# A change to a kernel

A Trainium2 kernel in raw Bass. Each change is traced through the code before it is run; then its result is given, and at the end why.

## The inputs

From the reference program:

~~~python
D_MODEL = 1024
BATCH = 1
SEQ = 1024
DEPTH = 1
DEC_BATCH = 8
DEC_SEQ = 4
PAST_LEN = 8192
PAGE_SIZE = 128
EPS = 1e-6
R_WIDTH = D_MODEL
R_HEAD = 64
R_HEADS = R_WIDTH // R_HEAD
R_DECAY_LORA = 64
R_AAA_LORA = 64
R_GATE_LORA = 128
R_COLS = 3 * R_WIDTH + R_DECAY_LORA + R_AAA_LORA + R_GATE_LORA
R_LN_EPS = 64e-5
S5_WIDTH = D_MODEL
S5_GROUP = 16
S5_GROUPS = S5_WIDTH // S5_GROUP
S5_STATE = 64
M_WIDTH = 2 * D_MODEL
M_HEAD = 64
M_HEADS = M_WIDTH // M_HEAD
M_GROUPS = 4
M_HPG = M_HEADS // M_GROUPS
M_STATE = 128
M_CONV = 4
M_CONV_DIM = M_WIDTH + 2 * M_GROUPS * M_STATE
SSD_CHUNK = 128
MEM_LEN = 256
XA_HEADS = 4
XA_HEAD_DIM = D_MODEL // XA_HEADS
D_FF = 4 * D_MODEL
N_BRANCH = 3
IN_SIZES = (N_BRANCH * D_MODEL, R_COLS, S5_WIDTH, M_WIDTH, M_CONV_DIM, M_HEADS)
IN_COLS = sum(IN_SIZES)
kernel_name = 'hybrid_rwkv7_s5_ssd_memxattn_step'
~~~

The reference program's inputs, by name, type and shape:

~~~text
x_prompt: float32 [1, 1024, 1024]
x_sample: float32 [8, 4, 1024]
cache_mem_k: float32 [1, 8, 256, 4, 256]
cache_mem_v: float32 [1, 8, 256, 4, 256]
state_rwkv: float32 [1, 8, 16, 64, 64]
state_rwkv_shift: float32 [1, 8, 3328]
state_s5_re: float32 [1, 8, 64, 64]
state_s5_im: float32 [1, 8, 64, 64]
state_conv: float32 [1, 8, 3, 3072]
state_ssm: float32 [1, 8, 32, 64, 128]
mem_prompt: float32 [1, 256, 1024]
norm_mix_pre: float32 [1, 1024]
norm_mix_post: float32 [1, 1024]
norm_xa_pre: float32 [1, 1024]
norm_xa_post: float32 [1, 1024]
norm_mlp_pre: float32 [1, 1024]
norm_mlp_post: float32 [1, 1024]
norm_mem: float32 [1, 1024]
w_in: float32 [1, 1024, 12576]
w_out: float32 [1, 1024, 1024]
rwkv_mu: float32 [1, 3328]
rwkv_w0: float32 [1, 1024]
rwkv_w2: float32 [1, 64, 1024]
rwkv_a0: float32 [1, 1024]
rwkv_a2: float32 [1, 64, 1024]
rwkv_g2: float32 [1, 128, 1024]
rwkv_k_k: float32 [1, 1024]
rwkv_k_a: float32 [1, 1024]
rwkv_r_k: float32 [1, 16, 64]
rwkv_ln_w: float32 [1, 1024]
rwkv_ln_b: float32 [1, 1024]
w_out_rwkv: float32 [1, 1024, 1024]
s5_a_re: float32 [1, 64, 64]
s5_a_im: float32 [1, 64, 64]
s5_log_dt: float32 [1, 64]
s5_b_re: float32 [1, 64, 64, 16]
s5_b_im: float32 [1, 64, 64, 16]
s5_c_re: float32 [1, 64, 16, 64]
s5_c_im: float32 [1, 64, 16, 64]
s5_d: float32 [1, 1024]
s5_w_glu: float32 [1, 1024, 1024]
w_out_s5: float32 [1, 1024, 1024]
m_conv_w: float32 [1, 4, 3072]
m_conv_b: float32 [1, 3072]
m_dt_bias: float32 [1, 32]
m_a_log: float32 [1, 32]
m_d: float32 [1, 32]
m_norm: float32 [1, 2048]
w_out_mamba: float32 [1, 2048, 1024]
xa_wq: float32 [1, 1024, 1024]
xa_wk: float32 [1, 1024, 1024]
xa_wv: float32 [1, 1024, 1024]
xa_wo: float32 [1, 1024, 1024]
mlp_w1: float32 [1, 1024, 4096]
mlp_w2: float32 [1, 4096, 1024]
~~~

## The kernel

This version passes the check below. Parts that the changes do not touch are left out, as marked.

~~~python
from contextlib import ExitStack
import concourse.bass as bass
from concourse import mybir
F32 = mybir.dt.float32
F32R = mybir.dt.float32r
I32 = mybir.dt.int32
ACT = mybir.ActivationFunctionType
ALU = mybir.AluOpType
AX = mybir.AxisListType
P = 128
D = 1024
KD = D // P
# ... lines 13 to 51 left out
    def __init__(self, k, ctx, name, tiles=KD):
# ... lines 53 to 98 left out
    while any(t is not None for t in due):
# ... lines 100 to 110 left out
        S = lambda n: k.keep(f"pw_{n}")
# ... lines 112 to 122 left out
        self.first, self.last, self.pace = self.edges[part], self.edges[part + 1], pace
        return self
    def at(self, b, c=0.0):
# ... lines 126 to 224 left out
        S = lambda n: k.sem(f"s5u_{n}")
# ... lines 226 to 305 left out
        S = lambda n: k.sem(f"s5p_{n}")
        self.rows_in, self.b_in, self.c_in, self.stated, self.d_in = S("rows_in"), S("b_in"), S("c_in"), S("states_in"), S("d_in")
        self.turned, self.turned_off, self.reduced, self.sines, self.spread = S("turned"), S("turned_off"), S("reduced"), S("sines"), S("spread")
        def sb(name, shape):
            return ctx.enter_context(k.nc.sbuf_tensor(f"s5p_{name}", shape, F32))
# ... lines 311 to 470 left out
        self.k, self.v, self.nc, self.at = k, v, k.nc, at
        S = lambda n: k.sem(f"s5w_{n}")
# ... lines 473 to 511 left out
        k, v, nc, bank = self.k, self.v, self.nc, self.k.bank[5]
# ... lines 513 to 535 left out
        v, bank, activation = self.v, self.k.bank[5], self.nc.scalar.activation
# ... lines 537 to 560 left out
class S5Scan:
    def __init__(self, k, v, at):
        self.k, self.v, self.nc, self.at = k, v, k.nc, at
        S = lambda n: k.sem(f"s5s_{n}")
        (self.sam_in, self.u_turned, self.s_turned, self.u_off, self.s_off, self.driven, self.s_driven, self.drive_off, self.s_drive_off, self.ys_done, self.ys_off,
         self.scanned, self.y_done, self.y_off) = (S(n) for n in ("sam_in", "u_turned", "s_turned", "u_off", "s_off", "driven", "s_driven", "drive_off", "s_drive_off",
# ... lines 567 to 571 left out
    def sync(self, sp):
        k, v = self.k, self.v
        for z in range(ZS):
# ... lines 575 to 578 left out
            sp.dma_start(v.U[:, s, :], k.u_dram[:, z, :]).then_inc(self.u_in[s], 16)
# ... lines 580 to 598 left out
    def tensor(self, pe, weights):
        k, v, nc, bank = self.k, self.v, self.nc, self.k.bank
        for z in range(ZS):
            s, q0 = z % 2, z * QP
            uT, ca, wb, toep = v.uT, v.ca[:, s], v.wb[:, s], v.toep[:, s]
            for i in range(2):
# ... lines 605 to 609 left out
                for j in range(4):
                    g = 4 * i + j
                    last = nc.tensor.transpose(bank[i][:, j * P:(j + 1) * P], v.U[:, s, g * P:(g + 1) * P], k.ident[:, :])
# ... lines 613 to 615 left out
            if z:
                pe.wait_ge(self.s_off, z)
# ... lines 618 to 622 left out
            pe.wait_ge(self.u_off, 2 * (z + 1))
            pe.wait_ge(self.s_off, z + 1)
# ... lines 625 to 665 left out
            for i in range(2):
                yield self.at(z, 0.62 + 0.05 * i)
                pe.wait_ge(self.y_off, 2 * (z + 1))
                for j in range(4):
                    t = 4 * i + j
                    last = nc.tensor.transpose(bank[i][:, j * P:(j + 1) * P], v.U[:, s, t * P:(t + 1) * P], k.ident[:, :])
# ... lines 672 to 686 left out
    def scalar(self, act):
        v, bank, activation = self.v, self.k.bank, self.nc.scalar.activation
        for z in range(ZS):
            s = z % 2
            for i in range(2):
# ... lines 692 to 695 left out
                activation(v.uT[:, 4 * i:4 * i + 4, 0:P], bank[i][:, :].rearrange("p (g n) -> p g n", g=4), ACT.Copy).then_inc(self.u_off, 1)
            yield self.at(z, 0.07)
            act.wait_ge(self.s_turned, z + 1)
            activation(v.uT[:, :, P:144], bank[4][:, 0:P].rearrange("p (g n) -> p g n", g=ZG), ACT.Copy).then_inc(self.s_off, 1)
# ... lines 700 to 707 left out
            for i in range(2):
                yield self.at(z, 0.53 + 0.05 * i)
                act.wait_ge(self.y_done, 2 * z + i + 1)
                activation(v.U[:, s, :].rearrange("b (t q h c) -> b t q h c", t=Q5, h=2, c=GC)[:, :, :, i, :],
# ... lines 712 to 762 left out
    def vector(self, dve):
        k, v, nc, tt, bank = self.k, self.v, self.nc, self.nc.vector.tensor_tensor, self.k.bank
        A, B, G, c, s = v.A, v.B, v.G, v.rc[:, :, :], v.rs[:, :, :]
        er, ei = [bank[2 + ri][:, :].rearrange("p (q n) -> p q n", q=QP) for ri in range(2)]
        for z in range(ZS):
# ... lines 768 to 775 left out
            tt(G[:, 0], A[:, :, :], B[:, :, :], ALU.add)
# ... lines 777 to 781 left out
            tt(G[:, 1], A[:, :, :], B[:, :, :], ALU.subtract)
            for ri in range(2):
                yield self.at(z, 0.23 + 0.02 * ri)
                dve.drain()
                for q in range(QP):
                    nc.vector.tensor_tensor_scan(out=G[:, ri, q, :], data0=v.mag8[:, q0 + q:q0 + q + 1].broadcast_to([P, P]), data1=G[:, ri, q, :], initial=0.0,
# ... lines 788 to 790 left out
            tt(A[:, :, :], G[:, 0], c, ALU.mult)
            tt(B[:, :, :], G[:, 1], s, ALU.mult)
# ... lines 793 to 798 left out
            tt(A[:, :, :], G[:, 0], s, ALU.mult)
            tt(B[:, :, :], G[:, 1], c, ALU.mult)
# ... lines 801 to 810 left out
            for ri, (x, y, o) in enumerate(((hr, hi, ALU.subtract), (hi, hr, ALU.add))):
# ... lines 812 to 815 left out
                dve.wait_ge(self.s_off, z + 1)
# ... lines 817 to 833 left out
def project_and_s5(k, pair, columns):
    nc = k.nc
    v = Kernel()
    with ExitStack() as ctx:
        def sb(name, shape):
            return ctx.enter_context(nc.sbuf_tensor(f"s5_{name}", shape, F32))
# ... lines 840 to 859 left out
        v.U, v.uT, v.rc, v.rs, v.G = sb("U", [P, 2, ZG * P]), sb("uT", [P, ZG, 144]), sb("rc", [P, QP, P]), sb("rs", [P, QP, P]), sb("G", [P, 2, QP, P])
        v.A, v.B, v.ta_, v.tb_ = sb("A", [P, QP, P]), sb("B", [P, QP, P]), sb("ta", [P, QP * 64]), sb("tb", [P, QP * 64])
        v.ab, v.tmp, v.ca, v.wb = sb("ab", [P, 2, QP, 8, GC]), sb("tmp", [P, QP, 9, GC]), sb("ca", [P, 2, 2, QP, 9, GC]), sb("wb", [P, 2, 2, QP, P])
        v.yr, v.pw2, v.sa, v.sb = sb("yr", [NB, TS, P]), sb("pw2", [P, 4, QP]), sb("sa", [P, NB, QP]), sb("sb", [P, NB, QP])
        period = 78.0
        at = lambda z, part: (0.65 + z + part) * period
# ... lines 866 to 886 left out
RC = 64
RN = SEQ // RC
KAPPA = 0.6065306597126334
BATCH = 4
class RwkvMasks:
    def __init__(self, k, v, room):
        self.k, self.v, self.nc = k, v, k.nc
        self.within, self.cross, self.strict = [room[:, i * P:(i + 1) * P] for i in range(3)]
        self.ones_made, self.kept = k.sem("rm_ones"), k.sem("rm_kept")
    def vector(self, dve):
        nc, v, k = self.nc, self.v, self.k
        yield 0
        for t in (self.within, self.cross, self.strict, v.reset[:, :]):
            nc.vector.memset(t, 1.0)
        dve.drain()
        nc.vector.memset(v.reset[:, 0:RW:RC], 0.0)
        nc.vector.memset(v.ex[:, :, 0:1], 1.0)
        dve.drain().then_inc(self.ones_made, 1)
        nc.vector.tensor_scalar(v.rest[:, 0:24], k.col["rwkv_mu"][:, 0:24], -1.0, 1.0, ALU.mult, ALU.add)
        nc.vector.tensor_scalar(v.rest[:, 24:32], k.col["rwkv_k_a"], -1.0, 1.0, ALU.mult, ALU.add)
        for h in HEADS:
            nc.vector.tensor_copy(v.eye[h, :], k.ident[h, h])
            nc.vector.tensor_copy(v.ones[h, :], k.ones64[h, h])
            nc.vector.scalar_tensor_tensor(out=v.centre[h, :], in0=k.ones64[h, h], scalar=-1.0 / 64, in1=k.ident[h, h], op0=ALU.mult, op1=ALU.add)
            nc.vector.tensor_copy(v.m_a[h, RC:2 * RC], k.upper[h, h])
            nc.vector.tensor_copy(v.m_k[h, RC:2 * RC], k.upper[h, h])
        yield 12
        dve.wait_ge(self.kept, 1)
        for h in HEADS:
            nc.vector.tensor_copy(v.m_a[h, 0:RC], self.within[h, h])
            nc.vector.tensor_copy(v.m_k[h, 0:RC], self.strict[h, h])
            nc.vector.tensor_copy(v.m_cross[h, :], self.cross[h, h])
        dve.drain()
    def pool(self, pool):
        def keep(at, pattern, base, mult):
            pool.affine_select(out=at, in_=at, compare_op=ALU.is_ge, fill=0.0, base=base, pattern=pattern, channel_multiplier=mult)
            return pool.drain()
        def blocks(t):
            return t.rearrange("p (a c) -> p a c", c=16)
        yield 1
        pool.wait_ge(self.ones_made, 1)
        keep(blocks(self.within), [[-16, 8], [0, 16]], 0, 1)
        keep(blocks(self.within), [[16, 8], [0, 16]], 15, -1)
        keep(self.within, [[1, P]], -1, -1)
        keep(blocks(self.cross), [[16, 8], [0, 16]], -1, -1)
        keep(self.strict, [[1, P]], -1, -1).then_inc(self.kept, 1)
class RwkvLora:
    def __init__(self, k, v, raw, d):
        self.k, self.v, self.nc, self.raw, self.d = k, v, k.nc, raw, d
        self.in_, self.mixed = [k.sem(f"rl_in{i}") for i in range(2)], k.sem("rl_mixed")
    def sync(self, sp):
        yield 0
        for i in range(2):
            sp.dma_start(self.raw[:, i, 1:1 + SEQ], self.k.proj[(24 + i) * P:(25 + i) * P, 0:SEQ]).then_inc(self.in_[i], 16)
    def vector(self, dve):
        nc, v, raw, d = self.nc, self.v, self.raw, self.d
        yield 10
        nc.vector.memset(raw[:, :, 0:1], 0.0)
        for i in range(2):
            dve.wait_ge(self.in_[i], 16)
            dve.drain()
            nc.vector.tensor_tensor(d[:, i, :], raw[:, i, 0:SEQ], raw[:, i, 1:1 + SEQ], ALU.subtract)
            dve.drain()
            mu = self.k.col["rwkv_mu"][:, 24 + i:25 + i]
            nc.vector.scalar_tensor_tensor(out=v.lora[:, i, :], in0=d[:, i, :], scalar=mu, in1=raw[:, i, 1:1 + SEQ], op0=ALU.mult, op1=ALU.add).then_inc(self.mixed, 1)
    def scalar(self, act):
        v, nc = self.v, self.nc
        yield 11
        act.wait_ge(self.mixed, 1)
        nc.scalar.activation(v.lora[0:64, 0, :], v.lora[0:64, 0, :], ACT.Tanh)
        act.wait_ge(self.mixed, 2)
        nc.scalar.activation(v.lora[:, 1, :], v.lora[:, 1, :], ACT.Sigmoid)
RW = RC * 8
ROUNDS = 2 * RP
# ... lines 961 to 967 stand in the diff
    return r * EACH[who] + sum(who in w for _, w in INVERSION[:s + 1])
def heads(mm, out, weights, x, **flags):
    mm(out[0:64, :], weights[0:64, :], x[0:64, :], **flags)
    return mm(out[64:128, :], weights[64:128, :], x[64:128, :], **flags)
def swapped(mm, out, weights, x, **flags):
    mm(out[64:128, :], weights[0:64, :], x[0:64, :], **flags)
    return mm(out[0:64, :], weights[64:128, :], x[64:128, :], **flags)
class Prepare:
    def __init__(self, k, v):
        self.k, self.v, self.nc = k, v, k.nc
        S = lambda n: k.sem(f"rp_{n}")
        self.in_, self.lw, self.w_sig, self.la, self.a_ready, self.mixed, self.k_sq, self.k_sum = (
            S("in"), S("lw"), S("w_sig"), S("la"), S("a_ready"), S("mixed"), S("k_sq"), S("k_sum"))
        self.zeroed, self.scaled, self.a_scaled = S("zeroed"), S("scaled"), S("a_scaled")
        self.k_rs, self.cum, self.decays, self.bon, self.bon_sum, self.bon_off, self.mats = (
            S("k_rs"), S("cum"), S("decays"), S("bon"), S("bon_sum"), S("bon_off"), S("mats"))
    def sync(self, sp, r):
        if r >= ROUNDS:
            return
        if r >= 1:
            sp.wait_ge(self.mixed, 3 * r)
        j, n = divmod(r, 2)
        for i in range(3):
            row = (i * 8 + j) * P
            if n == 0:
                sp.dma_start(self.v.raw[:, i, 1:1 + RW], self.k.proj[row:row + P, 0:RW]).then_inc(self.in_, 16)
            else:
                sp.dma_start(self.v.raw[:, i, :], self.k.proj[row:row + P, RW - 1:2 * RW]).then_inc(self.in_, 16)
    def tensor(self, pe, r, slot, gated):
        if not 0 <= r < ROUNDS:
            return
        k, v, bank = self.k, self.v, self.k.bank[7]
        j, n = divmod(r, 2)
        at, T = slice(n * RW, (n + 1) * RW), v.T
        if slot == 0:
            if r >= 1:
                pe.wait_ge(self.bon_off, r)
            if r >= 4:
                pe.wait_ge(gated, r - 3)
            for h in range(2):
                last = self.nc.tensor.matmul(bank[HEADS[h], :], v.w2a2[0:64, j * P + 64 * h:j * P + 64 * h + 64], v.lora[0:64, 0, at], start=True, stop=True)
            last.then_inc(self.lw, 1)
        elif slot == 2:
            pe.wait_ge(self.w_sig, r + 1)
            for h in range(2):
                last = self.nc.tensor.matmul(bank[HEADS[h], :], v.w2a2[64:128, j * P + 64 * h:j * P + 64 * h + 64], v.lora[64:128, 0, at], start=True, stop=True)
            last.then_inc(self.la, 1)
        elif slot == 6:
            pe.wait_ge(self.a_ready, r + 1)
            pe.wait_ge(self.k_sq, r + 1)
            heads(self.nc.tensor.matmul, bank, v.ones, T[5], start=True, stop=True).then_inc(self.k_sum, 1)
        elif slot == 12:
            pe.wait_ge(self.k_rs, r + 1)
            pe.wait_ge(self.bon, r + 1)
            heads(self.nc.tensor.matmul, bank, v.ones, T[6], start=True, stop=True).then_inc(self.bon_sum, 1)
    def scalar(self, act, r, slot):
        if not 0 <= r < ROUNDS:
            return
        k, v, bank, activation = self.k, self.v, self.k.bank[7], self.nc.scalar.activation
        j, T = r // 2, v.T
        if slot < 3:
            i = (1, 0, 2)[slot]
            if slot == 0:
                if r >= 1:
                    act.wait_ge(self.mats, r)
                act.wait_ge(self.in_, 48 * (r + 1))
                act.wait_ge(self.zeroed, r // 2 + 1)
            activation((T[1], T[6], T[7])[i], v.raw[:, i, 0:RW], ACT.Copy, scale=k.col["rwkv_mu"][:, i * 8 + j:i * 8 + j + 1]).then_inc(self.scaled, 1)
# ... lines 1036 to 1058 left out
    def vector(self, dve, r, slot, read):
# ... lines 1060 to 1065 left out
        D, V = (T[5], T[6], T[7]), v.V[:, x, :, :].rearrange("p c t -> p (c t)")
# ... lines 1067 to 1069 left out
        elif slot in (3, 4, 5):
            i = (1, 0, 2)[slot - 3]
            dve.wait_ge(self.scaled, 3 * r + slot - 2)
            if i == 2 and r >= 3:
                dve.wait_ge(read, 8 * (r - 2))
            stt(out=V if i == 2 else pm[:, i, :], in0=raw[:, i, 1:1 + RW], scalar=v.rest[:, i * 8 + j:i * 8 + j + 1], in1=(T[1], D[1], D[2])[i],
# ... lines 1076 to 1083 left out
            dve.wait_ge(self.a_scaled, r + 1)
            stt(out=T[7], in0=T[7], scalar=v.rest[:, 24 + j:25 + j], in1=pm[:, 1, :], op0=ALU.add, op1=ALU.mult)
        elif slot == 10:
            dve.drain()
            stt(out=T[6], in0=pm[:, 0, :], scalar=col["rwkv_r_k"][:, j:j + 1], in1=T[7], op0=ALU.mult, op1=ALU.mult).then_inc(self.bon, 1)
        elif slot == 11:
            dve.wait_ge(self.k_rs, r + 1)
            dve.wait_ge(self.decays, r + 1)
            stt(out=T[1], in0=pm[:, 1, :], scalar=col["rwkv_k_k"][:, j:j + 1], in1=T[5], op0=ALU.mult, op1=ALU.mult)
        elif slot == 12:
            tt(T[2], T[2], T[4], ALU.mult)
        elif slot == 13:
            dve.wait_ge(self.bon_sum, r + 1)
            tt(v.bonus[:, r % 4, :], k.bank[7][:, :], V, ALU.mult).then_inc(self.bon_off, 1)
        elif slot == 14:
            if r >= 3:
                dve.wait_ge(read, 8 * (r - 2))
            tt(v.AR[:, x, :, RC:2 * RC], chunked(pm[:, 0, :]), v.ex[:, :, 1:1 + RC], ALU.mult)
        elif slot == 15:
            self.nc.vector.tensor_copy(v.PC[:, x, :], v.ex[:, :, RC])
            dve.drain()
        elif slot == 16:
            stt(out=v.AR[:, x, :, 0:RC], in0=chunked(T[1]), scalar=-1.0, in1=v.ex[:, :, 0:RC], op0=ALU.mult, op1=ALU.mult)
        elif slot == 17:
            tt(v.B[:, x, :, :], chunked(T[1]), chunked(T[2]), ALU.mult)
        elif slot == 18:
            tt(v.K[:, x, :, :], chunked(T[7]), chunked(T[4]), ALU.mult)
            dve.drain().then_inc(self.mats, 1)
class Invert:
    def __init__(self, k, v):
        self.k, self.v, self.nc = k, v, k.nc
        self.pes, self.vs, self.as_ = [[k.sem(f"ri_{e}{p}") for p in range(2)] for e in ("pe", "dve", "act")]
    def banks(self, p):
        return self.k.bank[3 + 2 * p], self.k.bank[4 + 2 * p]
    def tensor(self, pe, r, slot, mats):
        if not 0 <= r < ROUNDS or slot not in STEPS:
            return
        mm, k, v = self.nc.tensor.matmul, self.k, self.v
        s, p = STEPS[slot]
        step, x, z, w = INVERSION[s][0], v.inv[p], r % 3, r % 2
        b0, b1 = self.banks(p)
        if slot == 0:
            pe.wait_ge(mats, r + 1)
        done_v, done_a = (evacuated(r, s - 1, "v"), evacuated(r, s - 1, "a")) if s else (r * EACH["v"], r * EACH["a"])
        if done_v:
            pe.wait_ge(self.vs[p], done_v)
        if done_a:
            pe.wait_ge(self.as_[p], done_a)
        for i in range(BATCH):
            c, q, q2 = p * BATCH + i, slice(i * RC, (i + 1) * RC), slice(2 * i * RC, 2 * (i + 1) * RC)
            AR, B, K, V, A = v.AR[:, z, c, :], v.B[:, z, c, :], v.K[:, z, c, :], v.V[:, z, c, :], v.ABR[:, w, c, 0:RC]
            if step == "gram":
                heads(mm, b0[:, q2], B, AR, start=True, stop=True)
                last = swapped(mm, b1[:, q2], K, AR, start=True, stop=True)
            elif step == "rows_kb":
                swapped(mm, b0[:, q], K, v.eye, start=True, stop=True)
                last = heads(mm, b1[:, q], B, v.eye, start=True, stop=True)
            elif step == "rows_vd":
                swapped(mm, b0[:, q], V, v.eye, start=True, stop=True)
                last = heads(mm, b1[:, q], A, v.eye, start=True, stop=True)
            elif step == "square":
                heads(mm, b0[:, q], A, x.D[:, i, :], start=True, stop=True)
                last = heads(mm, b1[:, q], x.D[:, i, :], A, start=True, stop=True)
            elif step == "fourth":
                heads(mm, b0[:, q], x.A2[:, i, :], x.DY[:, i, RC:2 * RC], start=True, stop=True)
                last = heads(mm, b1[:, q], x.DY[:, i, 0:RC], x.A2[:, i, :], start=True, stop=True)
            elif step in ("eighth", "twelfth", "whole"):
                last = heads(mm, b0[:, q], x.A4[:, i, :], (x.X if step == "eighth" else x.W)[:, i, :], start=True, stop=True)
# ... lines 1152 to 1160 stand in the diff
            return
        s, p = STEPS[slot]
        if "v" not in INVERSION[s][1]:
            return
        tt, copy, v = self.nc.vector.tensor_tensor, self.nc.vector.tensor_copy, self.v
        step, x, w, c = INVERSION[s][0], v.inv[p], r % 2, slice(p * BATCH, (p + 1) * BATCH)
        b0, b1 = self.banks(p)
        view = lambda bank: bank[:, 0:BATCH * RC].rearrange("p (i n) -> p i n", n=RC)
        wide = lambda bank: bank[:, :].rearrange("p (i n) -> p i n", n=2 * RC)
        mask = lambda m: m[:, :].unsqueeze(1).broadcast_to([P, BATCH, m.shape[1]])
        N = v.N[:, w, c, :]
        if slot == 0 and r >= 2:
            dve.wait_ge(read, 8 * (r - 1))
        if step == "square":
            dve.wait_ge(self.as_[p], evacuated(r, s - 1, "a"))
            tt(x.DY[:, :, RC:2 * RC], x.D[:, :, :], mask(v.eye), ALU.add)
        dve.wait_ge(self.pes[p], r * len(INVERSION) + s + 1)
        if step == "gram":
            tt(v.ABR[:, w, c, :], wide(b0), mask(v.m_a), ALU.mult)
            tt(x.O[:, :, :], wide(b0)[:, :, 0:RC], mask(v.m_cross), ALU.mult)
            last = tt(v.KX[:, w, c, :], wide(b1), mask(v.m_k), ALU.mult)
        elif step == "square":
            last = copy(x.DY[:, :, 0:RC], view(b0))
        elif step == "fourth":
            dve.wait_ge(self.vs[p], evacuated(r, s - 1, "v"))
            last = tt(x.X[:, :, :], view(b0), x.DY[:, :, RC:2 * RC], ALU.add)
        elif step in ("eighth", "twelfth", "whole"):
            dve.wait_ge(self.vs[p], evacuated(r, s - 1, "v"))
            last = tt((x.X if step == "whole" else x.W)[:, :, :], view(b0), x.X[:, :, :], ALU.add)
        elif step == "turn":
            last = copy(x.F[:, :, :], view(b0))
        else:
            dve.wait_ge(self.as_[p], evacuated(r, s - 1, "a"))
            last = tt(N, view(b1 if step == "cross2" else b0), x.G[:, :, :], ALU.add)
        last.then_inc(self.vs[p], 1)
    def scalar(self, act, r, slot):
        if not 0 <= r < ROUNDS or slot not in STEPS:
            return
        s, p = STEPS[slot]
        if "a" not in INVERSION[s][1]:
            return
        v = self.v
        step, x, c = INVERSION[s][0], v.inv[p], slice(p * BATCH, (p + 1) * BATCH)
        b0, b1 = self.banks(p)
        copy = lambda dst, bank: self.nc.scalar.activation(dst, bank[:, 0:BATCH * RC].rearrange("p (i n) -> p i n", n=RC), ACT.Copy)
        act.wait_ge(self.pes[p], r * len(INVERSION) + s + 1)
        if step == "rows_kb":
            copy(v.K[:, r % 3, c, :], b0)
            last = copy(v.B[:, r % 3, c, :], b1)
        elif step == "rows_vd":
            copy(x.D[:, :, :], b1)
            last = copy(v.V[:, r % 3, c, :], b0)
        elif step == "square":
# ... lines 1214 to 1230 stand in the diff
        return n - n // 16
    def tensor(self, pe, r, slot, vs, as_):
        if not 0 <= r < ROUNDS:
            return
        mm, v, w, z = self.nc.tensor.matmul, self.v, r % 2, r % 3
        both, state, out = self.k.bank[0], self.k.bank[1], self.k.bank[2]
        c, sub = divmod(slot, 3)
        n = 8 * r + c
        if c < 8:
            o, ST = out[:, c * RC:(c + 1) * RC], v.ST[:, c % 2, :]
            AR, B, K, V, N, KX, BR = v.AR[:, z, c, :], v.B[:, z, c, :], v.K[:, z, c, :], v.V[:, z, c, :], v.N[:, w, c, :], v.KX[:, w, c, :], v.ABR[:, w, c, RC:2 * RC]
            if sub == 0:
                if c == 0:
                    for p in range(2):
                        pe.wait_ge(vs[p], (r + 1) * EACH["v"])
                        pe.wait_ge(as_[p], (r + 1) * EACH["a"])
# ... lines 1247 to 1264 stand in the diff
                    pe.wait_ge(self.st_mm, self.carried(n))
# ... lines 1266 to 1278 stand in the diff
    def vector(self, dve, r, slot):
        if not 0 <= r < ROUNDS:
# ... lines 1281 to 1296 stand in the diff
            if r % 2:
                act.wait_ge(self.turned, r // 2 + 1)
                if r >= 2:
                    act.wait_ge(self.out, 32 * (r // 2))
                self.nc.scalar.activation(v.SO[:, :], self.k.bank[1][:, 0:RC], ACT.Copy).then_inc(self.t_off, 1)
            act.wait_ge(self.read, 8 * r + 8)
            if r >= 2:
                act.wait_ge(stored[r % 2], 16 * (r // 2))
            self.nc.scalar.activation(v.y[:, r % 2, :], self.k.bank[2][:, :], ACT.Copy).then_inc(self.y_off, 1)
    def sync(self, sp, r):
        if not 0 <= r < ROUNDS or r % 2 == 0:
            return
        j = r // 2
        sp.wait_ge(self.t_off, j + 1)
        for h in range(2):
            at = slice(64 * h, 64 * h + 64)
            sp.dma_start(self.k.out["rwkv_prompt"][0, 0, 2 * j + h], self.v.SO[at, :]).then_inc(self.out, 16)
class Finish:
    def __init__(self, k, v):
        self.k, self.v, self.nc = k, v, k.nc
        S = lambda n: k.sem(f"rf_{n}")
        self.summed, self.centred, self.squared, self.varsum, self.logged, self.rstd, self.gate, self.gated, self.stored = (
            S("summed"), S("centred"), S("squared"), S("varsum"), S("logged"), S("rstd"), S("gate"), S("gated"), [S("stored0"), S("stored1")])
    def tensor(self, pe, r, slot, bon_off, y_off):
        if not 0 <= r < ROUNDS:
            return
        k, v, bank = self.k, self.v, self.k.bank[7]
        j, n = divmod(r, 2)
        if slot == 15:
            pe.wait_ge(bon_off, min(ROUNDS, r + 4))
            if r:
                pe.wait_ge(self.gated, r)
            pe.wait_ge(y_off, r + 1)
            heads(self.nc.tensor.matmul, bank, v.centre, v.y[:, r % 2, :], start=True, stop=True).then_inc(self.summed, 1)
        elif slot == 19:
            pe.wait_ge(self.centred, r + 1)
            pe.wait_ge(self.squared, r + 1)
            heads(self.nc.tensor.matmul, bank, v.ones, v.F[0], start=True, stop=True).then_inc(self.varsum, 1)
        elif slot == 23:
            pe.wait_ge(self.logged, r + 1)
            self.nc.tensor.matmul(bank[:, :], v.g2[:, j * P:(j + 1) * P], v.lora[:, 1, n * RW:(n + 1) * RW], start=True, stop=True).then_inc(self.gate, 1)
    def vector(self, dve, r, slot):
        if not 0 <= r < ROUNDS:
            return
        k, v, bank = self.k, self.v, self.k.bank[7]
        tt, ts, stt = self.nc.vector.tensor_tensor, self.nc.vector.tensor_scalar, self.nc.vector.scalar_tensor_tensor
        j, y = r // 2, v.y[:, r % 2, :]
        if slot == 22:
            dve.wait_ge(self.rstd, r + 1)
            dve.wait_ge(self.centred, r + 1)
            stt(out=y, in0=y, scalar=k.col["rwkv_ln_w"][:, j:j + 1], in1=v.F[1], op0=ALU.mult, op1=ALU.mult)
        elif slot == 24:
            dve.drain()
            stt(out=y, in0=y, scalar=k.col["rwkv_ln_b"][:, j:j + 1], in1=v.bonus[:, r % 4, :], op0=ALU.add, op1=ALU.add)
        elif slot == 26:
            dve.wait_ge(self.gate, r + 1)
            dve.drain()
            tt(y, y, bank[:, :], ALU.mult).then_inc(self.gated, 1)
    def scalar(self, act, r, slot):
        if not 0 <= r < ROUNDS:
            return
        v = self.v
        if slot == 17:
            act.wait_ge(self.summed, r + 1)
            self.nc.scalar.activation(v.F[0], self.k.bank[7][:, :], ACT.Square).then_inc(self.squared, 1)
            self.nc.scalar.activation(v.y[:, r % 2, :], self.k.bank[7][:, :], ACT.Copy).then_inc(self.centred, 1)
        elif slot == 20:
            act.wait_ge(self.varsum, r + 1)
            if r:
                act.wait_ge(self.gated, r)
            self.nc.scalar.activation(v.F[1], self.k.bank[7][:, :], ACT.Ln, bias=self.k.eps[:, 2:3], scale=1.0 / 64).then_inc(self.logged, 1)
            act.wait_ge(self.logged, r + 1)
            self.nc.scalar.activation(v.F[1], v.F[1], ACT.Exp, scale=-0.5).then_inc(self.rstd, 1)
# ... lines 1370 to 1375 left out
def rwkv_rounds(k, v, prepare):
    nc = k.nc
    invert, scan, finish = Invert(k, v), Scan(k, v), Finish(k, v)
    with nc.Block() as block:
# ... lines 1380 to 1397 left out
        def _(dve):
            for q in range(-1, ROUNDS + 2):
                for slot in range(SLOTS):
                    invert.vector(dve, q, slot, scan.read)
                    scan.vector(dve, q - 1, slot)
                    prepare.vector(dve, q + 1, slot, scan.read)
# ... lines 1404 to 1414 left out
        self.W, self.x, self.kind, self.dst, self.gate, self.prev, self.after = W, x, kind, dst, gate, prev, after
class Sums:
    def __init__(self, k, ctx, tag, pair, inputs, jobs, banks, pace, columns):
        self.k, self.nc, self.pair, self.inputs, self.jobs, self.banks, self.pace, self.columns = k, k.nc, pair, inputs, jobs, banks, pace, columns
        self.base = len(columns.blocks)
        S = lambda n: k.sem(f"{tag}_{n}")
        two = lambda n: [S(f"{n}{s}") for s in range(2)]
# ... lines 1422 to 1427 left out
        def sb(name, shape, dtype):
            return ctx.enter_context(k.nc.sbuf_tensor(f"{tag}_{name}", shape, dtype))
# ... lines 1430 to 1437 left out
    def at(self, b, c=0.0):
# ... lines 1439 to 1455 left out
        for i, (src, after) in enumerate(self.inputs):
# ... lines 1457 to 1484 left out
    def store(self, act):
        for b, j in enumerate(self.jobs):
            yield self.at(b + 1, 0.3 if j.kind == "copy" else 1.8)
# ... lines 1488 to 1555 left out
    def evacuate_scalar(self, act):
        n = len(self.banks)
        for b, j in enumerate(self.jobs):
            if j.kind not in ("copy", "sigmoid"):
# ... lines 1560 to 1568 left out
            act.drain().then_inc(self.done if j.kind == "copy" else self.sig, 1)
    def evacuate_vector(self, dve):
        tt, n, sig = self.nc.vector.tensor_tensor, len(self.banks), 0
        for b, j in enumerate(self.jobs):
            if j.kind == "copy":
# ... lines 1574 to 1596 left out
class RwkvSamples:
    RECUR, TOKEN, FINISH = 80, 76, 396
    def __init__(self, k, v, region, small, begun, tails):
        self.k, self.v, self.nc, self.begun, self.tails = k, v, k.nc, begun, tails
        S = lambda n: k.sem(f"rx_{n}")
# ... lines 1602 to 1614 left out
        N = 64
        self.st, self.tmp, self.sw = [region[:, 4096 * i:4096 * (i + 1)].rearrange("p (i j) -> p i j", j=N) for i in range(3)]
        self.vt = region[:, 12288:12288 + TS * 6 * N].rearrange("p (t a n) -> p t a n", t=TS, a=6)
        self.yv = region[:, 13824:13824 + TS * N].rearrange("p (t n) -> p t n", t=TS)
        self.sa = region[:, 14080:14080 + N]
# ... lines 1620 to 1657 left out
    def tensor(self, pe):
        k, v, nc, bank = self.k, self.v, self.nc, self.k.bank
        T, W = self.T, RP * NS
# ... lines 1661 to 1747 left out
    def vector(self, dve):
        k, nc, T, W, bank = self.k, self.nc, self.T, RP * NS, self.k.bank
# ... lines 1750 to 1799 left out
        N = 64
        st, tmp, sw, vt = self.st, self.tmp, self.sw, self.vt
        Q = N // 4
        row = lambda t, a: vt[:, t, a, :].unsqueeze(1).broadcast_to([P, Q, N])
        colv = lambda x: x.unsqueeze(2).broadcast_to([P, Q, N])
# ... lines 1805 to 1873 left out
        S = lambda n: k.sem(f"tail_{n}")
# ... lines 1875 to 1898 left out
        sp.wait_ge(self.out, 16 * (3 + NB))
    def tensor(self, pe, mixed):
        for i, (a, n) in enumerate(self.groups):
            yield self.at(i)
            if i == 0:
                pe.wait_ge(self.in_, 32)
            if i == 1:
                pe.wait_ge(mixed, 1)
            if i >= 2:
                pe.wait_ge(self.copied, i - 1)
            for q in range(n):
                last = self.nc.tensor.transpose(self.k.bank[(3, 0)[i % 2]][0:TAIL, q * P:(q + 1) * P], self.tile[:, a + q, :], self.k.ident[:, :])
            last.then_inc(self.turned, 1)
    def vector(self, dve):
        for i, (a, n) in enumerate(self.groups):
            yield self.at(i) + 0.7
            dve.wait_ge(self.turned, i + 1)
            if i == self.shifts:
                dve.wait_ge(self.out, 32)
            c = a if a < RT else a - RT
            self.nc.vector.tensor_copy(self.rows[:, c * P:(c + n) * P], self.k.bank[(3, 0)[i % 2]][0:TAIL, 0:n * P]).then_inc(self.copied, 1)
def branch_sums(k, v, columns):
    nc, w = k.nc, k.w
    block = lambda W, b: W[:, b * P:(b + 1) * P]
    wm, wg, ws = w["w_out_mamba"][0], w["s5_w_glu"][0], w["w_out_s5"][0]
    gates = k.gates.rearrange("(g a p) t -> g a p t", g=3, p=P)
    jobs = [Job(block(wm[0:D], b), 0, "copy", k.m_dram[:, b, :]) for b in range(KD)]
    jobs += [Job(block(wg, b), 1, "sigmoid", k.glu_dram[:, b, :], prev=k.s5_dram[:, b, :]) for b in range(KD)]
    jobs += [Job(block(wm[D:MW], b), 2, "add_gate", k.m_dram[:, b, :], gate=gates[2, b], prev=k.m_dram[:, b, :], after=b) for b in range(KD)]
    jobs += [Job(block(ws, b), 3, "gate_add", k.m_dram[:, b, :], gate=gates[1, b], prev=k.m_dram[:, b, :], after=2 * KD + b) for b in range(KD)]
    inputs = [(k.ym_dram[:, 0:KD, :], ()), (k.s5_dram, ()), (k.ym_dram[:, KD:MZ, :], ()), (k.glu_dram, (2 * KD - 2, 2 * KD - 1))]
    with ExitStack() as ctx:
        pair = Pair(k, ctx, "sum_x")
        region = ctx.enter_context(nc.sbuf_tensor("sum_region", [P, 14144], F32))
        sums = Sums(k, ctx, "sum", pair, inputs, jobs, k.bank[4:8], 13.0, columns)
        late = 12.0
        tails = Tails(k, region, sums.x_lo)
        samples = RwkvSamples(k, v, region, sums.spare, sums.x_lo, tails)
        with nc.Block() as block:
            @block.sync
            def _(sp):
                weave(sums.load_x(sp), sums.weights(sp), sums.previous(sp), sums.gates(sp), later(samples.store(sp), late))
            @block.gpsimd
            def _(pool):
                weave(later(samples.sync(pool), late), tails.sync(pool))
            @block.tensor
            def _(pe):
                weave(sums.multiply(pe), later(samples.tensor(pe), late), tails.tensor(pe, samples.mixed))
            @block.scalar
            def _(act):
                weave(sums.high(act), sums.x_high(act), sums.evacuate_scalar(act), sums.store(act), later(samples.scalar(act), late))
            @block.vector
            def _(dve):
                weave(sums.low(dve), sums.x_low(dve), sums.evacuate_vector(dve), later(samples.vector(dve), late), tails.vector(dve))
    release_kept(k)
def rwkv(k, v):
    nc = k.nc
    with ExitStack() as ctx:
        def sb(name, shape):
            return ctx.enter_context(nc.sbuf_tensor(f"r_{name}", shape, F32))
        v.lora = sb("lora", [P, 2, SEQ])
        v.m_a, v.m_k, v.m_cross, v.eye, v.ones = sb("m_a", [P, 2 * RC]), sb("m_k", [P, 2 * RC]), sb("m_cross", [P, RC]), sb("eye", [P, RC]), sb("ones", [P, RC])
        v.centre = sb("centre", [P, RC])
        v.reset, v.rest = sb("reset", [P, RW]), sb("rest", [P, 32])
        v.AR, v.B, v.K, v.V = sb("AR", [P, 3, 8, 2 * RC]), sb("B", [P, 3, 8, RC]), sb("K", [P, 3, 8, RC]), sb("V", [P, 3, 8, RC])
        r0, r1 = k.ring[:, 0, :], k.ring[:, 1, :]
        v.N = r0[:, 0:1024].rearrange("p (w c n) -> p w c n", w=2, n=RC)
        v.ABR = r0[:, 1024:3072].rearrange("p (w c n) -> p w c n", w=2, n=2 * RC)
# ... lines 1967 to 1973 stand in the diff
        v.T = [work[:, i, :] for i in range(8)]
        v.inv = []
        for p in range(2):
            x = Kernel()
            m = sb(f"inv{p}", [P, 10, BATCH, RC])
            x.O, x.D, x.A2, x.A4, x.W, x.X, x.F, x.G = [m[:, i, :, :] for i in range(8)]
            x.DY = m[:, 8:10, :, :].rearrange("p a b n -> p (a b n)").rearrange("p (i n) -> p i n", n=2 * RC)
            v.inv.append(x)
        flat = m[:, :, :, :].rearrange("p a b n -> p (a b n)")
        d = work[:, 0:4, :].rearrange("p (a b) t -> p a (b t)", a=2)
        masks, lora = RwkvMasks(k, v, work[:, 4, :]), RwkvLora(k, v, flat[:, 0:2 * (1 + SEQ)].rearrange("p (a t) -> p a t", a=2), d)
        prepare = Prepare(k, v)
        with nc.Block() as block:
            @block.sync
            def _(sp):
                weave(lora.sync(sp))
                prepare.sync(sp, 0)
            @block.gpsimd
            def _(pool):
                weave(masks.pool(pool))
            @block.vector
            def _(dve):
                weave(masks.vector(dve), lora.vector(dve))
            @block.scalar
            def _(act):
                weave(lora.scalar(act))
        rwkv_rounds(k, v, prepare)
GH = 8
CH = SEQ // P
class MambaSteps:
    def __init__(self, k, m):
        self.k, self.m, self.nc = k, m, k.nc
        S = lambda n: k.sem(f"mdt_{n}")
        (self.loaded, self.dt_in, self.made, self.expd, self.logd, self.summed, self.scanned, self.decayed, self.weighed, self.turned, self.masks, self.endd,
         self.acum_out, self.off, self.d_in) = (S(n) for n in ("loaded", "dt_in", "made", "exp", "log", "summed", "scanned", "decayed", "weighed", "turned",
                                                               "masks", "endd", "acum_out", "off", "d_in"))
    def sync(self, sp):
        k, m = self.k, self.m
        yield 0
        for i, n in enumerate(("m_dt_bias", "m_a_log", "m_d")):
            sp.dma_start(m.hv[:, i:i + 1], k.w[n][0].rearrange("(h a) -> h a", a=1)).then_inc(self.loaded, 16)
        sp.dma_start(m.dtT, k.dt_dram).then_inc(self.dt_in, 16)
        yield 25
        sp.wait_ge(self.scanned, 1)
        sp.dma_start(k.acum_dram, m.acum).then_inc(self.acum_out, 16)
    def pool(self, pool):
        m = self.m
        yield 2
        pool.wait_ge(self.masks, 1)
        for first, pattern, base, mult in ((True, [[-TS, NB], [0, TS]], 0, 1), (False, [[TS, NB], [0, TS]], TS - 1, -1),
                                           (False, [[TS, NB], [1, TS]], 0, -1)):
            v = m.causal[:, :].rearrange("s (b t) -> s b t", t=TS)
            pool.affine_select(out=v, in_=v, compare_op=ALU.is_ge, fill=0.0, base=base, pattern=pattern, channel_multiplier=mult)
            pool.drain()
        for pattern, base, mult in (([[-TS, NB]], 0, 1), ([[TS, NB]], TS - 1, -1)):
            pool.affine_select(out=m.mine[:, :], in_=m.mine[:, :], compare_op=ALU.is_ge, fill=0.0, base=base, pattern=pattern,
                               channel_multiplier=mult)
            pool.drain()
        pool.engine_nop().then_inc(self.made, 1)
    def vector(self, dve):
        k, m, nc = self.k, self.m, self.nc
        tt = nc.vector.tensor_tensor
        t0, t1, ac, asm = m.t0, m.t1, m.acum[:, 0:SEQ].rearrange("h (c t) -> h c t", t=P), m.acum[:, SEQ:NT].rearrange("h (b t) -> h b t", t=TS)
        yield 1
        for t in (m.causal[:, :], m.mine[:, :]):
            nc.vector.memset(t, 1.0)
        dve.drain().then_inc(self.masks, 1)
        nc.vector.memset(m.reset, 1.0)
# ... lines 2042 to 2128 left out
        S = lambda n: k.sem(f"ms_{n}")
# ... lines 2130 to 2175 left out
        cv, bank = m.cv, k.bank
# ... lines 2177 to 2260 left out
        tt, cw, pad, bank = nc.vector.tensor_tensor, k.col["m_conv_w"], m.pad, k.bank
# ... lines 2262 to 2353 left out
        def sb(name, shape):
            return ctx.enter_context(nc.sbuf_tensor(f"m1_{name}", shape, F32))
# ... lines 2356 to 2389 left out
class MambaGroups:
    ORDER = (4, 5, 0, 1, 2, 3)
    CONV = (0.8, 1.6, 3.0, 4.0, 5.0, 6.0)
    N = 4 * CH
    def __init__(self, k, m, period, first):
        self.k, self.m, self.nc, self.period, self.first = k, m, k.nc, period, first
        S = lambda n: k.sem(f"mg_{n}")
        two = lambda n: [S(f"{n}{s}") for s in range(2)]
# ... lines 2398 to 2405 left out
    def at(self, n, part=0.0):
# ... lines 2407 to 2410 left out
    def end(self):
        return self.at(self.N, 5)
# ... lines 2413 to 2423 left out
    def load_decays(self, sp):
        for n in range(self.N):
# ... lines 2426 to 2452 left out
    def rows_tensor(self, pe):
        k, m, nc = self.k, self.m, self.nc
        for n in range(self.N):
# ... lines 2456 to 2467 left out
    def chunk_tensor(self, pe):
        k, m, nc = self.k, self.m, self.nc
        for n in range(self.N):
# ... lines 2471 to 2509 left out
    def conv_vector(self, dve):
# ... lines 2511 to 2514 left out
        for ci in range(24):
# ... lines 2516 to 2519 left out
            step = 0.2 if g else 0.1
# ... lines 2521 to 2530 left out
            for t in range(1, 4):
                yield self.conv_at(ci) + step * t * self.period
# ... lines 2533 to 2536 left out
    def rows_vector(self, dve):
        k, m, tt = self.k, self.m, self.nc.vector.tensor_tensor
        for n in range(self.N):
# ... lines 2540 to 2550 left out
    def chunk_vector(self, dve):
# ... lines 2552 to 2559 left out
        for n in range(self.N):
# ... lines 2561 to 2572 left out
            if n + 1 < self.N:
# ... lines 2574 to 2616 left out
    def chunk_scalar(self, act):
        k, m, activation = self.k, self.m, self.nc.scalar.activation
        for n in range(self.N):
# ... lines 2620 to 2662 left out
    def grow_pool(self, pool):
        m = self.m
        for n in range(self.N):
# ... lines 2666 to 2675 left out
        def sb(name, shape):
            return ctx.enter_context(nc.sbuf_tensor(f"m2_{name}", shape, F32))
# ... lines 2678 to 2709 left out
    columns = Columns(k, pair, parts, [k.w["w_out_mamba"][0][0:D, b * P:(b + 1) * P] for b in range(2)], split, k.bank[6:8])
    project_and_s5(k, pair, columns)
    with ExitStack() as ctx:
        def sb(name, shape):
            return ctx.enter_context(nc.sbuf_tensor(f"m_{name}", shape, F32))
# ... lines 2715 to 2735 left out
        S = lambda n: k.sem(f"bp_{n}")
# ... lines 2737 to 2790 left out
        S = lambda n: k.sem(f"bg_{n}")
# ... lines 2792 to 2871 left out
        S = lambda n: k.sem(f"bn_{n}")
# ... lines 2873 to 2979 left out
class PromptAttention:
    def __init__(self, k, products, work, region):
        self.k, self.nc, self.pr, self.times, self.pair, self.work = k, k.nc, products, products.times, products.pair, work
        S = lambda n: k.sem(f"pa_{n}")
# ... lines 2984 to 2991 left out
        self.tiles = [(0, 0), (0, 1), (1, 0), (1, 1), (1, 2), (2, 0), (2, 1), (2, 2)]
        T = self.times.start
        step = (34.0, 29.0, 18.0)
        self.start = [T[7 + p] + 2 + step[p] * i for p, i in self.tiles]
# ... lines 2996 to 3014 left out
        nc, bank = self.nc, self.k.bank
# ... lines 3016 to 3050 left out
        nc, bank, scale = self.nc, self.k.bank, 256 ** -0.5
# ... lines 3052 to 3082 left out
        nc, bank, scale = self.nc, self.k.bank, 256 ** -0.5
# ... lines 3084 to 3101 left out
        S = lambda n: k.sem(f"sa_{n}")
# ... lines 3103 to 3106 left out
        at = 7192
# ... lines 3108 to 3142 left out
        nc, bank = self.nc, self.k.bank
# ... lines 3144 to 3248 left out
class BackMlp:
# ... lines 3250 to 3252 left out
        S = lambda n: k.sem(f"ml_{n}")
# ... lines 3254 to 3264 left out
        self.visits, self.hidden_at, self.last_split, at, hv, n, ups = [], {}, {}, self.times.start[12], 0, 0, 0
# ... lines 3266 to 3286 left out
        self.of = [v for v in self.visits for _ in range(v.halves)]
        self.tiles = [(f, i) for f, c in enumerate(self.FINAL) for i in range(3)]
# ... lines 3289 to 3449 left out
    def turn(self, pe):
        for n, f, i, g, t, size, at in self.turns():
# ... lines 3452 to 3459 left out
        for n, f, i, g, t, size, at in self.turns():
# ... lines 3461 to 3468 left out
        for n, f, i, g, t, size, at in self.turns():
# ... lines 3470 to 3477 left out
def back(k, pair):
    nc, w = k.nc, k.w
    with ExitStack() as ctx:
        def sb(name, shape):
            return ctx.enter_context(nc.sbuf_tensor(f"b_{name}", shape, F32))
# ... lines 3483 to 3502 left out
        with nc.Block() as block:
# ... lines 3504 to 3510 left out
            def _(pe):
                weave(products.multiply(pe, ready), norms.tensor(pe), norms.tensor2(pe), prompt.tensor(pe), samples.tensor(pe), samples.probs_tensor(pe),
                      mlp.multiply(pe), mlp.sums(pe), mlp.turn(pe))
# ... lines 3514 to 3528 left out
        S = lambda n: k.sem(f"ft_{n}")
# ... lines 3530 to 3533 left out
        def sb(name, shape):
            return ctx.enter_context(k.nc.sbuf_tensor(f"ft_{name}", shape, F32))
# ... lines 3536 to 3555 left out
        transpose, bank = self.nc.tensor.transpose, self.k.bank
# ... lines 3557 to 3643 left out
        S = lambda n: k.sem(f"fm_{n}")
# ... lines 3645 to 3647 left out
        def sb(name, shape):
            return ctx.enter_context(k.nc.sbuf_tensor(f"fm_{name}", shape, F32))
# ... lines 3650 to 3684 left out
        nc, bank = self.nc, self.k.bank
# ... lines 3686 to 3717 left out
        nc, bank = self.nc, self.k.bank
# ... lines 3719 to 3729 left out
        nc, bank = self.nc, self.k.bank
# ... lines 3731 to 3784 left out
    def act(name, scope, tiles=KD):
# ... lines 3786 to 3806 left out
        def sb(name, shape):
            return ctx.enter_context(nc.sbuf_tensor(name, shape, F32))
# ... lines 3809 to 3813 left out
        k.bank = [ctx.enter_context(nc.psum_tensor(f"bank{i}", [P, 512], F32)) for i in range(8)]
# ... lines 3815 to 3870 left out
        outs[name] = nc.dram_tensor(f"out_{name}_dram", shape, _mybir.dt.from_np(_np.dtype("float32")), kind="ExternalOutput").ap()
# ... lines 3872 to 3874 left out
~~~

## The check

Each version is built for the chip and then run in the instruction-level simulator with its race detector on. The run must end, and the outputs must be finite and agree with the reference within bounds. A version can fail by a data race, a semaphore race, a deadlock, NaN or inf, wrong values, a read of memory that it has not written, or a refusal by the build. The simulator fills memory that was never written with NaN and refuses most reads of bytes that still belong to an earlier tile.

## Change 1, to the kernel above

~~~diff
--- before.py
+++ after.py
@@ -961,7 +961,7 @@
 SLOTS = 28
 HEADS = (slice(0, 64), slice(64, 128))
 INVERSION = [("gram", "v"), ("rows_kb", "a"), ("rows_vd", "a"), ("square", "va"), ("fourth", "va"), ("eighth", "v"), ("twelfth", "v"), ("whole", "v"),
-             ("turn", "va"), ("cross1", "v"), ("cross2", "v"), ("cross3", "v")]
+             ("turn", "va"), ("cross1", "va"), ("cross2", "va"), ("cross3", "v"), ("through", "a")]
 STEPS = {p + (0 if s == 0 else 2 * s + 1): (s, p) for s in range(len(INVERSION)) for p in range(2)}
 EACH = {w: sum(w in who for _, who in INVERSION) for w in "va"}
 def evacuated(r, s, who):
@@ -1152,9 +1152,16 @@
             elif step == "turn":
                 heads(mm, b0[:, q], x.O[:, i, :], x.X[:, i, :], start=True, stop=True)
                 last = heads(mm, b1[:, q], x.X[:, i, :], v.eye, start=True, stop=True)
+            elif step == "cross1":
+                heads(mm, b0[:, q], x.F[:, i, :], x.G[:, i, :], start=True, stop=True)
+                last = heads(mm, b1[:, q], AR[:, 0:RC], v.eye, start=True, stop=True)
+            elif step == "cross2":
+                heads(mm, b1[:, q], x.F[:, i, :], v.N[:, w, c, :], start=True, stop=True)
+                last = swapped(mm, b0[:, q], v.KX[:, w, c, 0:RC], V, start=True, stop=True)
+            elif step == "cross3":
+                last = heads(mm, b0[:, q], x.F[:, i, :], v.N[:, w, c, :], start=True, stop=True)
             else:
-                y = x.G[:, i, :] if step == "cross1" else v.N[:, w, c, :]
-                last = heads(mm, (b1 if step == "cross2" else b0)[:, q], x.F[:, i, :], y, start=True, stop=True)
+                last = heads(mm, b1[:, q], x.A2[:, i, :], v.N[:, w, c, :], start=True, stop=True)
         last.then_inc(self.pes[p], 1)
     def vector(self, dve, r, slot, read):
         if not 0 <= r < ROUNDS or slot not in STEPS:
@@ -1214,17 +1221,22 @@
             last = copy(x.A2[:, :, :], b1)
         elif step == "fourth":
             last = copy(x.A4[:, :, :], b1)
+        elif step == "turn":
+            last = copy(x.G[:, :, :], b1)
+        elif step == "cross1":
+            last = copy(x.A2[:, :, :], b1)
+        elif step == "cross2":
+            last = copy(v.KX[:, r % 2, c, 0:RC], b0)
         else:
-            last = copy(x.G[:, :, :], b1)
+            last = copy(v.AR[:, r % 3, c, 0:RC], b1)
         last.then_inc(self.as_[p], 1)
 class Scan:
     def __init__(self, k, v):
         self.k, self.v, self.nc = k, v, k.nc
         S = lambda n: k.sem(f"rs_{n}")
-        self.r_mm, self.r_off, self.u_mm, self.u_off, self.s_mm, self.s_off, self.read = (
-            S("r_mm"), S("r_off"), S("u_mm"), S("u_off"), S("s_mm"), S("s_off"), S("read"))
+        self.u_mm, self.u_off, self.s_mm, self.s_off, self.read = S("u_mm"), S("u_off"), S("s_mm"), S("s_off"), S("read")
         self.y_off, self.turned, self.t_off, self.out = S("y_off"), S("turned"), S("t_off"), S("out")
-        self.kx_mm, self.vk_mm, self.st_mm, self.kv_mm = S("kx_mm"), S("vk_mm"), S("st_mm"), S("kv_mm")
+        self.vk_mm, self.st_mm, self.kv_mm = S("vk_mm"), S("st_mm"), S("kv_mm")
     def updates(self, r, c):
         return r * 8 + c
     def carried(self, n):
@@ -1247,18 +1259,17 @@
                     if r:
                         pe.wait_ge(self.y_off, r)
                 if n % 16 == 0:
-                    swapped(mm, both[:, 0:RC], KX[:, 0:RC], V, start=True, stop=True).then_inc(self.r_mm, 1)
+                    heads(mm, both[:, 0:RC], N, KX[:, 0:RC], start=True, stop=True).then_inc(self.u_mm, 1)
                 else:
                     if c == 0:
-                        swapped(mm, both[:, 0:RC], KX[:, 0:RC], V, start=True, stop=False).then_inc(self.kx_mm, 1)
+                        heads(mm, both[:, 0:RC], N, KX[:, 0:RC], start=True, stop=False)
                     pe.wait_ge(self.s_off, self.updates(r, c))
-                    pe.wait_ge(self.kx_mm, self.carried(n))
-                    heads(mm, both[:, 0:RC], AR[:, 0:RC], ST, start=False, stop=True).then_inc(self.r_mm, 1)
+                    heads(mm, both[:, 0:RC], AR[:, 0:RC], ST, start=False, stop=True).then_inc(self.u_mm, 1)
                     heads(mm, state[:, 0:RC], v.eye, ST, start=True, stop=False).then_inc(self.st_mm, 1)
+                if c:
+                    pe.wait_ge(self.read, n)
                 swapped(mm, o, V, KX[:, RC:2 * RC], start=True, stop=False).then_inc(self.vk_mm, 1)
             elif sub == 1:
-                pe.wait_ge(self.r_off, n + 1)
-                heads(mm, both[:, 0:RC], N, v.R, start=True, stop=True).then_inc(self.u_mm, 1)
                 pe.wait_ge(self.vk_mm, n + 1)
                 if n % 16:
                     heads(mm, o, ST, AR[:, RC:2 * RC], start=False, stop=False)
@@ -1266,13 +1277,12 @@
                 elif r:
                     pe.wait_ge(self.t_off, r // 2)
                 swapped(mm, state[:, 0:RC], K, V, start=n % 16 == 0, stop=False).then_inc(self.kv_mm, 1)
-            else:
                 pe.wait_ge(self.u_off, n + 1)
                 pe.wait_ge(self.kv_mm, n + 1)
                 heads(mm, state[:, 0:RC], B, v.U, start=False, stop=True).then_inc(self.s_mm, 1)
                 heads(mm, o, v.U, BR, start=False, stop=True).then_inc(self.read, 1)
                 if c < 7:
-                    swapped(mm, both[:, 0:RC], v.KX[:, w, c + 1, 0:RC], v.V[:, z, c + 1, :], start=True, stop=False).then_inc(self.kx_mm, 1)
+                    heads(mm, both[:, 0:RC], v.N[:, w, c + 1, :], v.KX[:, w, c + 1, 0:RC], start=True, stop=False)
         elif slot == 24 and w:
             pe.wait_ge(self.s_off, self.updates(r, 8))
             heads(mm, state[:, 0:RC], v.ST[:, 0, :], v.eye, start=True, stop=True).then_inc(self.turned, 1)
@@ -1281,16 +1291,13 @@
             return
         v, c, sub = self.v, slot // 3, slot % 3
         if c < 8 and sub == 0:
-            dve.wait_ge(self.r_mm, 8 * r + c + 1)
-            self.nc.vector.tensor_copy(v.R[:, :], self.k.bank[0][:, 0:RC]).then_inc(self.r_off, 1)
+            dve.wait_ge(self.u_mm, 8 * r + c + 1)
+            self.nc.vector.tensor_copy(v.U[:, :], self.k.bank[0][:, 0:RC]).then_inc(self.u_off, 1)
     def scalar(self, act, r, slot, stored):
         if not 0 <= r < ROUNDS:
             return
         v, c, sub = self.v, slot // 3, slot % 3
         if c < 8 and sub == 1:
-            act.wait_ge(self.u_mm, 8 * r + c + 1)
-            self.nc.scalar.activation(v.U[:, :], self.k.bank[0][:, 0:RC], ACT.Copy).then_inc(self.u_off, 1)
-        elif c < 8 and sub == 2:
             act.wait_ge(self.s_mm, 8 * r + c + 1)
             self.nc.scalar.activation(v.ST[:, (c + 1) % 2, :], self.k.bank[1][:, 0:RC], ACT.Copy, scale=v.PC[:, r % 3, c:c + 1]).then_inc(self.s_off, 1)
         elif slot == 24:
@@ -1967,7 +1974,7 @@
         v.F = [r0[:, 3072:3584], r0[:, 3584:4096]]
         v.KX = r1[:, 0:2048].rearrange("p (w c n) -> p w c n", w=2, n=2 * RC)
         v.y = r1[:, 3072:4096].rearrange("p (w t) -> p w t", w=2)
-        v.PC, v.ST, v.R, v.U, v.SO = sb("PC", [P, 3, 8]), sb("ST", [P, 2, RC]), sb("R", [P, RC]), sb("U", [P, RC]), sb("SO", [P, RC])
+        v.PC, v.ST, v.U, v.SO = sb("PC", [P, 3, 8]), sb("ST", [P, 2, RC]), sb("U", [P, RC]), sb("SO", [P, RC])
         v.ex = sb("ex", [P, 8, 1 + RC])
         v.bonus, v.raw, v.pm = sb("bonus", [P, 4, RW]), sb("raw", [P, 3, 1 + RW]), sb("pm", [P, 2, RW])
         work = sb("work", [P, 8, RW])
~~~

### Trace

1. The hunks, in order.
- INVERSION: "cross1" and "cross2" become "va" and "through" ("a") is added. That gives 13 steps and changes STEPS and EACH.
- Invert.tensor: new matmuls into b0/b1 (banks 3/4 for p=0, 5/6 for p=1). They read AR[:, 0:RC], KX[:, 0:RC], V, N and x.A2.
- Invert.scalar: new copies into x.A2, v.KX[..., 0:RC] and v.AR[..., 0:RC].
- Scan.__init__: r_mm, r_off and kx_mm are removed.
- Scan.tensor sub 0: bank 0 gets N with KX, then AR with ST. The kx_mm wait goes and a `read` wait is added.
- Scan.tensor: sub 2 is merged into sub 1, and the bank 0 opener for c+1 is now `heads`.
- Scan.vector copies bank 0 to v.U. Scan.scalar writes ST at sub 1.
- v.R is removed.

2. Counts. Step s≥1 sits at slot p+2s+1, so s=12 gives slots 25 and 26, inside SLOTS=28. "v" steps: gram, square, fourth, eighth, twelfth, whole, turn, cross1, cross2, cross3, so EACH["v"]=10. "a" steps: rows_kb, rows_vd, square, fourth, turn, cross1, cross2, through, so EACH["a"]=8. Each step increments vs or as_ once. The waits come from `evacuated` and `len(INVERSION)`, so the counts agree. In the round ending at r=15, the scan waits vs≥160 and as_≥128, which are reached.

3. Values. Write a for AR[:, 0:RC], laid out [k,t]. The old path formed R = KX^T V + a^T S and then U = N^T R.
- cross1 transposes a with v.eye, so x.A2 = a^T, laid out [t,k].
- through forms A2^T N = a N, laid out [k,t'], and copies it into AR. The scan's (aN)^T S equals N^T a^T S.
- cross2 forms swapped(KX, V). KX and V both sit on swapped partitions (gram and rows_vd use `swapped`), so the product returns to the natural head partitions and overwrites KX[..., 0:RC].
- `heads(N, KX[:, 0:RC])` then gives N^T KX^T V, with N on the natural partitions.

The sum equals the old U. All shapes are [64,64] per head.

4. New Invert accesses.
- x.A2 is last read by PE in "fourth". ACT's cross1 copy waits pes for step 9, and matmuls complete in program order.
- b1 in cross1: PE waits as_ through "turn", which covers the copy of G out of b1.
- cross2: PE waits vs and as_ through cross1, so both banks are free. DVE reads b1 and ACT reads b0, which are different banks. In cross1 it is the reverse.
- The KX overwrite waits pes for cross2, whose `last` is the matmul reading KX. DVE's gram write of KX reaches ACT through PE's vs wait.
- cross3 writes b0 after as_ covers the cross2 copy.
- through writes b1 after vs covers cross3, so N is final. The next gram waits r*EACH of both.
- The AR overwrite follows PE's reads in gram and cross1 through pes. Prepare rewrites the slot behind `read ≥ 8*(r-2)`.

DVE writes of N: cross2 waits `as_ ≥ evacuated(r,s-1,"a")` and pes, and PE had already waited vs for the previous N write. All operands are SBUF fp32 at partition 0 or 64, which is legal.

5. Banks 0 and U across engines.
- n=0: PE writes bank 0 and u_mm=1. DVE copies and u_off=1. PE waits u_off≥1, reads U, then opens bank 0 for c=1.
- n=1: PE waits s_off≥1, accumulates, u_mm=2. DVE overwrites U. The readers of U for n=0 come before that matmul on PE, so completion order covers them.
- n=8 (r=1, c=0): the opener comes after the u_off≥8 wait of n=7. n=16 and n=127 follow the same pattern.

State bank 1: the eye·ST write follows s_off≥n. For n%16==0 the write follows the t_off wait. ACT's ST write waits s_mm. Bank 2 at c=0 waits y_off≥r. No cross-engine gap is left here.

6. Do two row tiles ever write the same bank and quadrant unordered? The Trainium skill, "PSUM — Partial Sum Buffer", states that TensorE writes from different row tiles into one bank × quadrant collide unless software synchronises them. `heads` writes partitions 0:64 from rows 0:64, and `swapped` writes them from rows 64:128.
- Scan bank 0: all writers are now `heads`, so each quadrant keeps one row tile and the kx_mm wait has nothing left to guard.
- Bank 2: `swapped(o, V, ...)` follows `heads(o_prev, U, BR)` of chunk n-1. The old order came through the u and r waits. The added `pe.wait_ge(self.read, n)` for c≥1 covers it: at n=1 read≥1, at n=127 read≥127. At c=0, y_off implies read≥8r. `vk_mm ≥ n+1` precedes the `heads` onto o.
- Bank 1: st_mm≥carried(n) precedes swapped K,V, and kv_mm precedes heads B,U. At n%16==0, heads of n-1 is followed by the turn, then t_off. At n=8, eye·ST is `heads`, behind s_off.
- Invert cross2: b1 gets only `heads` and b0 only `swapped`. The steps on either side are separated by vs and as_ waits.

Each switch of row tile has a wait.

7. Accumulation groups. Bank 0's opener has start=True and the closer start=False, with no other start in bank 0 between them. In bank 2, start=True for chunk c clears bits only after chunk c-1 is complete. The flags are unchanged elsewhere.

8. Deadlock from merging sub 2 into sub 1. The printed DVE order per slot is invert, scan, prepare. The PE and ACT orders (lines 1380 to 1397 and 1404 onward) are left out.
- PE scan at slot 3c+1 waits u_off, from DVE at slot 3c, which waits u_mm from PE at slot 3c. That is an earlier slot.
- ACT scan at slot 3c+1 waits s_mm from PE in the same slot. PE's waits in that slot need ACT results of earlier slots: invert waits step s-1, at least two slots back. Prepare slot 2 needs w_sig, whose slot is not printed. Finish slot 19 needs slot 17.
- Finish slot 15 waits y_off and bon_off of earlier rounds or slots.
- ACT at slots 25/26 waits pes, and PE waits vs from slots 23/24.
- Prepare's DVE wait on `read ≥ 8*(r-2)` for r=q+1 needs scan round q-2, finished one q earlier.

`read` and s_off now arrive one slot earlier, which removes waiting rather than adding it. The printed lines show no cycle.

9. Semaphore ambiguity. u_mm now has one increment per n, on PE only, and u_off has one per n on DVE. PE waiting on its own `read` matches increments in order. ST[(c+1)%2] is rewritten after s_mm, which follows its last readers at chunk c-1. At slot 24, ST[:,0] is read behind s_off≥8r+8. Nothing references v.R or the removed semaphores.

10. Forecast. The algebra matches, the slots fit, and each new cross-engine access has a wait. The riskiest access is `swapped(mm, o, V, KX[:, RC:2*RC])` into bank 2, which comes soon after the previous chunk's `heads` write from the other row tile. `pe.wait_ge(self.read, n)` closes it. The remaining exposure is rounding from reassociating N and the unprinted engine orders. The version is expected to pass.

Verdict before the run: it passes the check (chance of passing: 80 in 100).

### Result

The version passed the check. It also gave the right result on a Trainium2 chip.

## Why change 1 passed

A near version failed with a data race:

~~~text
PsumBankConflict: PSUM bank conflict (core 0): PE WRITE(bank2) and the earlier PE WRITE(bank2) both use PSUM bank 2, partitions 64-95, and nothing orders them: the earlier instruction is PE instruction #12428 and engine PE is only synchronized with PE instructions through #12426. PSUM collision: two Tensor Engine matmuls from different row tiles (stationary operands at SBUF partitions 64 and 0, tiling mode 64x64) write the same PSUM bank quadrant (partitions 64-127 and 64-127) without ordering. The PE array runs different row tiles of one tiling mode concurrently; on trn2 this is NRT error 1004 (PSUM_COLLISION) at 4 or more fp32 columns per matmul and silently wrong sums at 1-2 columns.
[cut]
~~~

From that version to this one:

~~~diff
--- before.py
+++ after.py
@@ -1267,4 +1267,6 @@
                     heads(mm, both[:, 0:RC], AR[:, 0:RC], ST, start=False, stop=True).then_inc(self.u_mm, 1)
                     heads(mm, state[:, 0:RC], v.eye, ST, start=True, stop=False).then_inc(self.st_mm, 1)
+                if c:
+                    pe.wait_ge(self.read, n)
                 swapped(mm, o, V, KX[:, RC:2 * RC], start=True, stop=False).then_inc(self.vk_mm, 1)
             elif sub == 1:
~~~

The weakest place is PSUM bank 2 in `Scan.tensor`. Chunk n-1 ends with `heads(mm, o, v.U, BR, start=False, stop=True).then_inc(self.read, 1)`, whose second matmul writes partitions 64:128 from stationary rows 64:128. Chunk n then issues `swapped(mm, o, V, KX[:, RC:2 * RC], ...)`, whose first matmul writes partitions 64:128 from rows 0:64. The columns differ, but bank and quadrants are the same.

The rule is in the message and agrees with the Trainium skill, "PSUM — Partial Sum Buffer": TensorE writes from different row tiles into one bank and quadrant need software ordering. The message's row tiles 64 and 0 on partitions 64-127 of bank 2 fit this pair. Of the bank 2 writes in `Scan.tensor`, it is also the only switch of row tile that the added wait newly orders.

Before the change, no new wait was needed: `pe.wait_ge(self.kx_mm, self.carried(n))` waited for a matmul issued after the `read` matmul, and matmuls complete in order. The change drops that wait. The remaining `s_off` wait follows `s_mm`, which is raised one `heads` call before `read`.

`if c: pe.wait_ge(self.read, n)` restores the order. At c = 0, `pe.wait_ge(self.y_off, r)` does it, since ScalarE raises `y_off` only after `act.wait_ge(self.read, 8 * r + 8)`. No chip run of the near version is shown.

The trace in hindsight. Step 6 decided it, finding the bank 2 pair and the `read` wait. One statement there is false and one is too broad. "The old order came through the u and r waits": chunk n-1's waits come before its `read` matmul, and chunk n's come after its `swapped` write to bank 2; the order came from the `kx_mm` wait. "the kx_mm wait has nothing left to guard": true for bank 0, of which the step says it, but the wait also ordered bank 2, as the near version's conflict shows; only the added `read` wait makes it dispensable there. The counts hold: EACH 10 and 8, slots 25 and 26, totals 160 and 128. Step 8 rested on the left-out PE and ScalarE orders. The pass settles that doubt and the rounding doubt.

To carry over. When a change removes a PE wait in a chain that mixes `heads` and `swapped` matmuls, check every PSUM bank that wait ordered through in-order completion, not only the bank it was named for. Each switch of row tile in one tiling mode within a bank and quadrant needs a wait or an explicit drain that covers the earlier matmul's completion.
